# A change to a kernel

A Trainium2 kernel in Tile for eight cores. Each change is traced through the code before it is run; then its result is given, and at the end why.

## The inputs

From the reference program:

~~~python
D_MODEL = 1024
BATCH = 1
SEQ = 2048
DEPTH = 1
SSM_WIDTH = 512
SSM_GROUP = 16
SSM_GROUPS = SSM_WIDTH // SSM_GROUP
SSM_STATE = 64
ATT_HEADS = 8
ATT_HEAD_DIM = 64
ATT_WIDTH = ATT_HEADS * ATT_HEAD_DIM
KV_LATENT = 128
IDX_HEADS = 4
IDX_HEAD_DIM = 64
TOPK_MAX = 256
Q_BLOCK = 128
FFN_HIDDEN = ((-(-8 * D_MODEL // 3) + 255) // 256) * 256
IN_SIZES = (SSM_WIDTH, ATT_WIDTH, KV_LATENT, IDX_HEADS * IDX_HEAD_DIM, IDX_HEAD_DIM, IDX_HEADS, D_MODEL, D_MODEL)
D_IN = sum(IN_SIZES)
EPS = 1e-6
kernel_name = "hybrid_s5_dsa_swiglu_adaln"
~~~

The reference program's inputs, by name, type and shape, before any split over the cores:

~~~text
x: bfloat16 [1, 2048, 1024]
c: bfloat16 [1, 1024]
w_mod: bfloat16 [1, 1024, 6144]
b_mod: bfloat16 [1, 6144]
norm1_g: bfloat16 [1, 1024]
w_in: bfloat16 [1, 1024, 3524]
ssm_a_re: bfloat16 [1, 32, 64]
ssm_a_im: bfloat16 [1, 32, 64]
ssm_log_dt: bfloat16 [1, 32]
ssm_b_re: bfloat16 [1, 32, 64, 16]
ssm_b_im: bfloat16 [1, 32, 64, 16]
ssm_c_re: bfloat16 [1, 32, 16, 64]
ssm_c_im: bfloat16 [1, 32, 16, 64]
ssm_d: bfloat16 [1, 512]
w_ssm_glu: bfloat16 [1, 512, 2048]
b_ssm_glu: bfloat16 [1, 2048]
kv_norm_g: bfloat16 [1, 128]
idx_k_norm_g: bfloat16 [1, 64]
w_uk: bfloat16 [1, 128, 8, 64]
w_uv: bfloat16 [1, 128, 8, 64]
w_attn_proj: bfloat16 [1, 512, 1024]
w_out: bfloat16 [1, 1024, 1024]
norm2_g: bfloat16 [1, 1024]
w_ffn_gate: bfloat16 [1, 1024, 2816]
w_ffn_up: bfloat16 [1, 1024, 2816]
w_ffn_down: bfloat16 [1, 2816, 1024]
final_g: bfloat16 [1024]
~~~

## The kernel

This version passes the check below. Parts that the changes do not touch are left out, as marked.

~~~python
import math
import numpy as np
import concourse.bass as bass
from concourse import mybir
from concourse.replica_groups import PhysicalAddress, get_dma_mask_from_physical, logical_to_physical_core_id
F32 = mybir.dt.float32
BF16 = mybir.dt.bfloat16
F16 = mybir.dt.float16
ACT = mybir.ActivationFunctionType
OP = mybir.AluOpType
AX = mybir.AxisListType
CORES = ("core_a", "core_b", "hbm")
GROUPS = [list(range(8))]
EPS = 1e-6
NEG = -1.0e30
MAGIC = 12582912.0
TWO_PI = 2.0 * math.pi
D, HID, TOPK = 1024, 2816, 256
C_XS, C_Q, C_IX, C_GA = 0, 512, 1024, 1476
N_IX = 452
SPAN = 2.0 ** 13
DELTA = SPAN * 2.0 ** -31
QS = 256.0
NEG_S = -3.0 * SPAN
NIT = 16
NST = 8
NITA = 15
RING = 6
NPRE = 4
def input_shard_spec():
    return {
        "w_mod": (None, None, CORES),
        "b_mod": (None, CORES),
    }
def kernel(tc, ins, outs):
    nc = tc.nc
    out = outs[0]
    vec, act, pool, pe, sp = nc.vector, nc.scalar, nc.gpsimd, nc.tensor, nc.sync
    import contextlib
    st = contextlib.ExitStack()
    with st:
# ... lines 42 to 45 left out
        ring = st.enter_context(tc.sbuf_pool(name="ring", bufs=1))
        phase = contextlib.ExitStack()
        st.enter_context(phase)
        def newpool(name):
            phase.close()
            return phase.enter_context(tc.sbuf_pool(name=name, bufs=1, reuse_waits="tile"))
        er = newpool("er")
        ps = st.enter_context(tc.psum_pool(name="ps", bufs=4))
        pl = st.enter_context(tc.psum_pool(name="pl", bufs=2))
        def T(shape, dt, name, p=cst, **kw):
            return p.tile(list(shape), dt, name=name, **kw)
        def mmps(name="mm"):
            return ps.tile([128, 512], F32, name=name, tag="mm")
        def allgather(dst, src, stream=None):
            with tc.collective(replica_groups=GROUPS, shared_outs=[dst], sems=1, stream=stream) as cc:
                (r,) = cc.sems
                n = len(src.shape) - 1
                f = " ".join("abcd"[:n])
                inc = cc.remote_dma_broadcast_einops(dst, src, remote_sem=r, repeat=f"R p {f} -> S p R {f}")
                cc.wait_inc(r, inc, acquire=[dst])
        def alltoall(dst, src, stream=None):
            with tc.collective(replica_groups=GROUPS, shared_outs=[dst], sems=1, stream=stream) as cc:
                (r,) = cc.sems
                inc = cc.remote_dma_broadcast_einops(
                    dst, src, remote_sem=r, rearrange="R (S c) f -> S (R c) f", sizes={"S": 8, "R": 8})
                cc.wait_inc(r, inc, acquire=[dst])
        ET = mybir.EngineType
# ... lines 73 to 87 left out
        def wview(name, c0=None, c1=None):
            v = ins[name][0]
            if c0 is not None:
                v = v[:, c0:c1]
            return v.rearrange("(k p) n -> p k n", p=128)
# ... lines 93 to 109 left out
        def bcast(ap_1d, n, name):
            t = T([128, n], BF16, name)
            pool.dma_start(t[:], ap_1d.unsqueeze(0).broadcast_to([128, n]))
            return t
        gc = bcast(ins["kv_norm_g"][0], 128, "gc")
        gk = bcast(ins["idx_k_norm_g"][0], 64, "gk")
        idb = T([128, 128], BF16, "idb")
# ... lines 117 to 123 left out
        def rsqrt_pool(dst, src, w):
            pool.tensor_tensor(out=dst, in0=src, in1=mhalf[:, 0:w], op=OP.pow)
        tp = ps.tile([128, 512], BF16, name="tp", tag="mm")
# ... lines 127 to 154 left out
        for kh in range(2):
            pm = pl.tile([128, 1024], F32, name="pm", tag="pb")
# ... lines 157 to 161 left out
        tp2 = ps.tile([128, 512], BF16, name="tp2", tag="mm")
# ... lines 163 to 184 left out
        def wtile(name, shape, view, after=None):
            t = T(shape, BF16, name, ring, tag="w", bufs=RING)
            if after is not None:
                vec.tensor_copy(t[:, 0, 0:1], after)
            sp.dma_start(t[:], view)
            return t
        pidg = pool.partition_id()
        def mine(name, pat):
            v = ins[name][0].rearrange("(g s) " + pat + " -> s g " + pat, s=8)
            return v[bass.ds(pidg, 1)].rearrange("o g " + pat + " -> (o g) " + pat)
# ... lines 195 to 222 left out
        pts_ = [pl.tile([128, 1024], F32, name="pix", tag="pb") for _ in range(2)]
        trs = {}
        def xtrans(k):
            tx = mmps("tx")
            for k2 in range(2):
                for t in range(2):
                    pe.transpose(tx[:, 256 * k2 + 128 * t:256 * k2 + 128 * t + 128], xn[:, t, 128 * (k + k2):128 * (k + k2) + 128], idf[:])
                trs[k + k2] = tx[:, 256 * k2:256 * k2 + 256]
        def proj(k):
            for t in range(2):
                for i, u in enumerate((uh, ul)):
                    pe.matmul(pts_[t][:, 0:N_IX], lhsT=u[:, k, 128 * t:128 * t + 128], rhs=wix[:, k, :],
                              start=(k == 0 and i == 0), stop=(k == 7 and i == 1))
# ... lines 236 to 252 left out
        svt = ps.tile([128, 512], BF16, name="svt", tag="mm")
# ... lines 254 to 273 left out
        kth = ps.tile([128, 1024], F16, name="kth", tag="mm")
# ... lines 275 to 282 left out
        KT = T([128, 8, 256], F16, "KT", big, tag="KT")
# ... lines 284 to 286 left out
        cth = ps.tile([128, 1024], F16, name="cth", tag="mm")
# ... lines 288 to 292 left out
        cT = kv[:, :, 0:256]
        cN = kv[:, :, 256:512].rearrange("p r (t c) -> p r t c", t=2)
        xst = T([128, 4, 256], BF16, "xst", big, tag="xst")
        def xs_gen():
            for gp in range(2):
                px = mmps("px")
                for g2 in range(2):
                    g = 2 * gp + g2
                    for k in range(8):
                        pe.matmul(px[:, 256 * g2:256 * g2 + 256], lhsT=wxs[:, k, 128 * g:128 * g + 128], rhs=uh[:, k, :], start=(k == 0), stop=(k == 7))
                        if k % 2:
                            yield
                act.copy(xst[:, 2 * gp:2 * gp + 2, :].rearrange("p a b -> p (a b)"), px[:])
# ... lines 306 to 309 left out
        def q_ops(t):
# ... lines 311 to 315 left out
            def f3():
                vec.tensor_tensor(out=qlo[:], in0=qnb, in1=qh[:], op=OP.subtract)
                th = ps.tile([128, 1024], F16, name="thq", tag="mm")
                for h in range(4):
                    pe.transpose(th[:, 128 * h:128 * h + 128], qh[:, h].rearrange("p a b -> p (a b)"), idh[:])
                act.copy(qhT[:, :, 128 * t:128 * t + 128], th[:, 0:512].rearrange("p (h q) -> p h q", h=4))
                for h in range(4):
                    pe.transpose(th[:, 512 + 128 * h:640 + 128 * h], qlo[:, h].rearrange("p a b -> p (a b)"), idh[:])
                act.copy(qlT[:, :, 128 * t:128 * t + 128], th[:, 512:1024].rearrange("p (h q) -> p h q", h=4))
# ... lines 325 to 363 left out
        def low_edge():
            vec.tensor_scalar(wn[:], wrow[:], 0.0, None, op0=OP.min)
            vec.tensor_reduce(out=lo[:], in_=wn[:], axis=AX.X, op=OP.add)
            vec.tensor_scalar(lo[:], lo[:], gkm[:, 0:1], 8.02 * QS, op0=OP.mult, op1=OP.mult)
            vec.tensor_scalar(L0[:], lo[:], -(2.0 ** -10) * SPAN, None, op0=OP.add)
        md = newpool("md")
        def pt_(name, shape=(128, 4)):
            return T(list(shape), F32, name, md)
        def ptt(o, a, b, op):
            pool.tensor_tensor(out=o, in0=a, in1=b, op=op)
        def pts(o, a, s1, s2, o1, o2=None):
            if o2 is None:
                pool.tensor_scalar(o, a, s1, None, op0=o1)
            else:
                pool.tensor_scalar(o, a, s1, s2, op0=o1, op1=o2)
        are, aim = svec[:, 0:4], svec[:, 4:8]
# ... lines 380 to 399 left out
        NP = 9
# ... lines 401 to 405 left out
        def outer(o, v, w):
            ptt(o, v.unsqueeze(1).broadcast_to([128, 4, NP]), w.unsqueeze(2).broadcast_to([128, 4, NP]), OP.mult)
# ... lines 408 to 429 left out
        tiles = ((accA, 128, 1024), (accB, 256, 2048))
# ... lines 431 to 447 left out
        def tables():
            act.activation(mg[:], mg[:], ACT.Exp)
            act.activation(trg[:].rearrange("p a g n -> p (a g n)"), angf, ACT.Sin, scale=TWO_PI)
            act.activation(lb[:], lba[:], ACT.Sin, scale=TWO_PI)
# ... lines 452 to 454 left out
        def ctab(i):
            tcp = ps.tile([128, 512], BF16, name="tcp", tag="mm")
            pe.transpose(tcp[:, 0:64], crow[:, i].rearrange("p a b -> p (a b)"), idb[0:64, 0:64])
            act.copy(crt[:, i].rearrange("p g c -> p (g c)"), tcp[:, 0:64])
            act.mul(crn[:, i].rearrange("p g c -> p (g c)"), tcp[:, 0:64], -1.0)
# ... lines 460 to 470 left out
        accs = [a[:].rearrange("p r j -> p (r j)") for a in (accA, accB)]
        cst_t = lng
        jkA = T([128, 1024], BF16, "jkA", md, tag="rl", bufs=3)
        def tiny(name, w=1):
            return T([128, w], F32, name, sml, tag=name, bufs=2)
        def countA(neg_thr, name):
            c = tiny(name)
            act.activation(jkA[:], accs[0], ACT.Sign, bias=neg_thr, accum_out=c[:])
            return c
# ... lines 480 to 482 left out
        for hf in (0, 1):
# ... lines 484 to 486 left out
        for hf in range(2):
# ... lines 488 to 509 left out
        def bc16(a):
            return a.unsqueeze(2).broadcast_to([128, 4, 16])
        bbr = pt_("bbr", (128, 4, 16))
        bbi = pt_("bbi", (128, 4, 16))
# ... lines 514 to 520 left out
        WET = T([128, 4, 8, 16], BF16, "WET", md)
        WSWT = T([128, 4, 8, 16], BF16, "WSWT", md)
        WY = T([128, 4, 9, 16], BF16, "WY", md)
        WY2 = T([128, 4, 9, 16], BF16, "WY2", md)
        def pair(dst, n, terms, op):
            os_ = []
            for q, (kd, coef) in enumerate(terms):
                o = T([128, 4, 9, 16], F32, f"pr{q}", md, tag=f"pr{q}")
                ptt(o[:, :, 0:n, :], coef.unsqueeze(2).broadcast_to([128, 4, n, 16]),
                    trg[:, kd, :, 0:n].unsqueeze(3).broadcast_to([128, 4, n, 16]), OP.mult)
                os_.append(o[:, :, 0:n, :])
            ptt(dst[:], os_[0], os_[1], op)
        pair(WET, 8, ((0, bbr[:]), (1, bbi[:])), OP.subtract)
        X = T([128, 4, 256], BF16, "X", big, tag="X")
        alltoall(X[:].rearrange("p g j -> p (g j)"), xst[:].rearrange("p g j -> p (g j)"))
        pair(WSWT, 8, ((1, bbr[:]), (0, bbi[:])), OP.add)
        for hf in (0, 1):
            ptt(lng[:, hf], lng[:, hf], lnrs[hf][:], OP.subtract)
        pair(WY, 9, ((2, crt[:, 0]), (3, crt[:, 1])), OP.subtract)
        def f_cst():
            act.activation(cst_t[:], lng[:], ACT.Sin, scale=TWO_PI)
# ... lines 542 to 545 left out
        def countB(thr, name):
            c = tiny(name)
            vec.tensor_scalar(j16, y16, thr, None, op0=OP.is_ge, op1=OP.add, accum_out=c[:])
            return c
        wukT = T([128, 4, 128], BF16, "wukT", md, tag="dgd")
        qT = T([128, 4, 256], F16, "qT", md, tag="zc")
        qlat = T([128, 8, 256], F16, "qlat", big)
        qlv = qlat[:].rearrange("p (a b) j -> p a b j", b=2)
        def f_wuk():
            tw = ps.tile([128, 512], BF16, name="tw", tag="mm")
            for hp in range(4):
                pe.transpose(tw[:, 128 * hp:128 * hp + 128], wuk[:, 128 * hp:128 * hp + 128], idb[:])
            act.copy(wukT[:].rearrange("p a b -> p (a b)"), tw[:])
        def f_q(gp):
            pq = mmps("pq")
            for g2 in range(2):
                hp = 2 * gp + g2
                for k in range(8):
                    pe.matmul(pq[:, 256 * g2:256 * g2 + 256], lhsT=wq[:, k, 128 * hp:128 * hp + 128], rhs=uh[:, k, :],
                              start=(k == 0), stop=(k == 7))
            act.copy(qT[:, 2 * gp:2 * gp + 2, :].rearrange("p a b -> p (a b)"), pq[:])
        def f_ql(h2, hh):
            pa = mmps("pqa")
            for i in range(2):
                hp = 2 * hh + i
                pe.matmul(pa[:, 256 * i:256 * i + 256], lhsT=wukT[64 * h2:64 * h2 + 64, hp, :],
                          rhs=qT[64 * h2:64 * h2 + 64, hp, :], start=True, stop=True)
            act.mul(qlv[:, 2 * hh:2 * hh + 2, h2, :], pa[:].rearrange("p (a j) -> p a j", a=2), 0.125)
        sga = T([128, 8, 256], BF16, "sga", big, tag="qhl")
        sgb = T([128, 8, 256], BF16, "sgb", big)
        def f_gate(i, fp):
            dst = (sga, sgb)[i // 2]
            pg = mmps("pg")
            for f2 in range(2):
                for k in range(8):
                    c0 = 128 * (2 * fp + f2)
                    pe.matmul(pg[:, 256 * f2:256 * f2 + 256], lhsT=wg[i][:, k, c0:c0 + 128], rhs=uh[:, k, :],
                              start=(k == 0), stop=(k == 7))
            f0 = 4 * (i % 2) + 2 * fp
            act.activation(dst[:, f0:f0 + 2, :].rearrange("p a b -> p (a b)"), pg[:], ACT.Sigmoid)
        gbc = T([128, 3, D], BF16, "gbc", big)
        mrow = T([24, 128], BF16, "mrow")
        def f_row():
            tpm = ps.tile([128, 512], BF16, name="tpm", tag="mm")
            pe.transpose(tpm[0:24, 0:128], m24[:], idb[:])
            act.copy(mrow[:], tpm[0:24, 0:128])
        def f_gbc(i):
            pb_ = pl.tile([128, 1024], F32, name="pbc", tag="pb")
            for k in range(8):
                pe.matmul(pb_[:, 128 * k:128 * k + 128], lhsT=idb[0:24, 8 * i + k:8 * i + k + 1].broadcast_to([24, 128]),
                          rhs=mrow[:], start=True, stop=True)
            return pb_
        wes = {}
        def f_we(src, nm):
            dst = T([128, 4, 128], BF16, nm, md, tag="wsw" if nm == "WSW" else nm)
            wes[nm] = dst
            tt_ = ps.tile([128, 512], BF16, name="tt_", tag="mm")
            for g in range(4):
                pe.transpose(tt_[:, 128 * g:128 * g + 128], src[:, g].rearrange("p l c -> p (l c)"), idb[:])
            act.copy(dst[:].rearrange("p g m -> p (g m)"), tt_[:])
        ss = {}
        WT = T([128, 4, 128], BF16, "WT", md)
        def f_toep():
            fpad = T([128, 4, 240], BF16, "fpad", md)
            ypad = T([128, 4, 256], BF16, "ypad", md)
            ss["pads"] = (fpad, ypad)
            pair(WY2, 9, ((3, crn[:, 0]), (2, crn[:, 1])), OP.add)
            pool.memset(fpad[:], 0.0)
            pool.memset(ypad[:], 0.0)
            ss["dgd"] = dgd = T([128, 4, 128], BF16, "dgd", md, tag="dgd")
            for g in range(4):
                pts(dgd[:, g, :], idf[:], svec[:, 8 + g:9 + g], None, OP.mult)
            pool.tensor_copy(fpad[:, :, 112:128], WET[:, :, 7, :])
            pool.tensor_copy(ypad[:, :, 128:256], WY[:, :, 0:8, :].rearrange("p g l c -> p g (l c)"))
        def f_ptz():
            (fpad, ypad), dgd = ss["pads"], ss["dgd"]
            ptz = pl.tile([128, 1024], F32, name="ptz", tag="pb")
            for g in range(4):
                for l in range(8):
                    pe.matmul(ptz[:, 128 * g:128 * g + 128], lhsT=fpad[:, g, 112 - 16 * l:240 - 16 * l],
                              rhs=ypad[:, g, 128 - 16 * l:256 - 16 * l], start=(l == 0), stop=False)
                pe.matmul(ptz[:, 128 * g:128 * g + 128], lhsT=idb[:], rhs=dgd[:, g, :], start=False, stop=True)
            act.copy(WT[:].rearrange("p g m -> p (g m)"), ptz[:, 0:512])
        def f_ep(gp):
            if gp == 0:
# ... lines 631 to 634 left out
            for g2 in range(2):
                g = 2 * gp + g2
                pe.matmul(pe1[:, 256 * g2:256 * g2 + 256], lhsT=wes["WE"][:, g, :], rhs=X[:, g, :], start=True, stop=True)
                pe.matmul(pe2[:, 256 * g2:256 * g2 + 256], lhsT=wes["WSW"][:, g, :], rhs=X[:, g, :], start=True, stop=True)
            sl = slice(2 * gp, 2 * gp + 2)
            t1 = T([128, 512], F32, "t1", md, tag="rl", bufs=3)
# ... lines 641 to 644 left out
        def f_zs(gp):
            Ep, Zs = ss["Ep"], ss["Zs"]
            for g in (2 * gp, 2 * gp + 1):
                vec.tensor_tensor_scan(out=Zs[:, g, 1:256], data0=m8[:, g:g + 1].broadcast_to([128, 255]), data1=Ep[:, g, 0:255],
                                       initial=0.0, op0=OP.mult, op1=OP.add)
            if gp == 0:
                ss["zc"] = T([128, 4, 256], BF16, "zc", md, tag="zc")
                ss["zsn"] = T([128, 4, 256], BF16, "zsn", md, tag="zsn")
                pool.memset(ss["zc"][:, :, 0:1], 0.0)
                pool.memset(ss["zsn"][:, :, 0:1], 0.0)
            sl = slice(2 * gp, 2 * gp + 2)
            ptt(ss["zc"][:, sl, 1:256], Zs[:, sl, 1:256], CTt[:, sl, 0:255], OP.mult)
            ptt(ss["zsn"][:, sl, 1:256], Zs[:, sl, 1:256], STt[:, sl, 0:255], OP.mult)
        gy = T([128, 4, 256], BF16, "gy", big, tag="xst")
        def f_y(gp):
            py = mmps("py")
            for g2 in range(2):
                g = 2 * gp + g2
                o = py[:, 256 * g2:256 * g2 + 256]
                pe.matmul(o, lhsT=WT[:, g, :], rhs=X[:, g, :], start=True, stop=False)
                pe.matmul(o, lhsT=WY[:, g, 1:9, :].rearrange("p l c -> p (l c)"), rhs=ss["zc"][:, g, :], start=False, stop=False)
                pe.matmul(o, lhsT=WY2[:, g, 1:9, :].rearrange("p l c -> p (l c)"), rhs=ss["zsn"][:, g, :], start=False, stop=True)
            act.activation(gy[:, 2 * gp:2 * gp + 2, :].rearrange("p a b -> p (a b)"), py[:], ACT.Gelu_apprx_tanh)
        from functools import partial as P_
        fill = {0: [f_wuk, P_(f_q, 0)], 1: [P_(f_q, 1)], 2: [P_(f_we, WET, "WE"), P_(f_ql, 0, 0)],
                3: [P_(f_we, WSWT, "WSW"), P_(f_ql, 0, 1)], 4: [P_(f_ql, 1, 0), f_cst], 5: [P_(f_ep, 0), P_(f_ql, 1, 1)],
                6: [P_(f_ep, 1), f_toep], 7: [P_(f_gate, 0, 0)], 8: [P_(f_zs, 0), P_(f_gate, 0, 1)], 9: [P_(f_zs, 1), P_(f_gate, 1, 0)],
                10: [P_(f_gate, 1, 1)], 11: [P_(f_gate, 2, 0)], 12: [P_(f_gate, 2, 1), P_(f_gate, 3, 0)],
                13: [f_ptz, P_(f_gate, 3, 1)], 14: [P_(f_y, 0)], 15: [P_(f_y, 1), f_row]}
        tw_ = [dict(lo=L0[:, t:t + 1], cs=[]) for t in range(2)]
        nw = T([128, NIT + 1], F32, "nw", sml, bufs=1)
        ttA = tiny("ttA")
        def begin(t):
            z = tw_[t]
            z["hi"] = tiny(f"hi{t}")
            vec.tensor_scalar(z["hi"][:], z["lo"], SPAN, None, op0=OP.add)
            ms = []
            for e in range(2):
                m, n_ = tiny(f"m{t}{e}"), tiny(f"n{t}{e}")
                vec.tensor_scalar(m[:], z["cs"][e][:], cuts[t], NEG, op0=OP.is_lt, op1=OP.mult)
                vec.tensor_scalar(n_[:], z["cs"][e][:], cuts[t], -NEG, op0=OP.is_ge, op1=OP.mult)
                ms.append((m, n_))
            for e, edge in enumerate(edges):
                l2, h2 = tiny(f"l{t}{e}"), tiny(f"h{t}{e}")
                vec.tensor_scalar(l2[:], ms[e][0][:], edge, z["lo"], op0=OP.add, op1=OP.max)
                vec.tensor_scalar(h2[:], ms[e][1][:], edge, z["hi"][:, 0:1], op0=OP.add, op1=OP.min)
                z["lo"], z["hi"] = l2[:], h2
            z["wd"] = tiny(f"wd{t}")
            vec.tensor_tensor(out=z["wd"][:], in0=z["hi"][:], in1=z["lo"], op=OP.subtract)
            z["wt"] = T([128, NIT + 1], F32, f"wt{t}", sml, bufs=1)
            vec.tensor_scalar(z["wt"][:], pw2[:], z["wd"][:, 0:1], 0.5, op0=OP.mult, op1=OP.mult)
        vec.tensor_copy(y16, accs[1])
        tw_[0]["cs"] = csA
        tw_[1]["cs"] = [countB(edges[e], f"pd{e}") for e in range(2)]
# ... lines 699 to 705 left out
        def stepA():
            i = itA[0]
            itA[0] += 1
            nt = state[0][0]
            c = countA(nt[:, 0:1], "cA")
            sg_ = tiny("sgA")
            act.activation(sg_[:], c[:], ACT.Sign, bias=ncut[:, 0:1])
            state[0][2] = sg_
            if i + 1 < NITA:
                n2 = tiny("ntA")
                act.activation(n2[:], sg_[:], ACT.Identity, scale=nw[:, i + 1:i + 2], bias=nt[:, 0:1])
                state[0][0] = n2
        for i in range(NIT):
            tt, wt = state[1]
            ib = i % NST
            ix = ib if ib == NST - 1 else ib + 1
            c = countB(tt, "cB")
            dl = tiny("dlB")
# ... lines 724 to 727 left out
            if ib == NST - 1:
                th_ = tiny("thB")
                vec.tensor_scalar(th_[:], tn[:], wt[:, ib:ib + 1], None, op0=OP.add)
                if loB is None:
                    ta = tiny("taB")
                    vec.scalar_tensor_tensor(out=ta[:], in0=tn[:], scalar=-1.0, in1=th_[:], op0=OP.mult, op1=OP.max)
# ... lines 734 to 736 left out
                l2 = tiny("l2B")
                if loB is None:
                    vec.tensor_tensor(out=l2[:], in0=tn[:], in1=fz[:], op=OP.subtract)
                else:
                    vec.scalar_tensor_tensor(out=l2[:], in0=tn[:], scalar=fz[:, 0:1], in1=loB, op0=OP.subtract, op1=OP.add)
                w2 = tiny("w2B")
                vec.scalar_tensor_tensor(out=w2[:], in0=fz[:], scalar=2.0, in1=wt[:, ib:ib + 1], op0=OP.mult, op1=OP.add)
                if i + 1 < NIT:
                    wt = T([128, NIT + 1], F32, "wtB", sml, bufs=1)
                    vec.tensor_scalar(wt[:], pw2[:], w2[:, 0:1], 0.5, op0=OP.mult, op1=OP.mult)
                    loB = l2[:]
                    vec.tensor_scalar(y16, accs[1], loB, None, op0=OP.subtract)
                    state[1] = [wt[:, 0:1], wt]
                else:
                    state[1] = [l2, w2]
            if i == 0:
# ... lines 753 to 755 left out
                state[0] = [ttA, tw_[0]["wt"], None]
            elif i <= NITA - 2:
                stepA()
            for fn in fill.get(i, ()):
                fn()
        mbA = T([128, 1024], BF16, "mbA", big)
        mbB = T([128, 2048], BF16, "mbB", big)
        mbs = (mbA, mbB)
        def finish(t):
            tot = 1024 * (t + 1)
            if t == 0:
                sgh = tiny("sgh")
                vec.tensor_scalar(sgh[:], state[0][2][:], -1.0, 0.5, op0=OP.add, op1=OP.mult)
                loA = tiny("loA")
                vec.scalar_tensor_tensor(out=loA[:], in0=sgh[:], scalar=state[0][1][:, NITA - 1:NITA], in1=state[0][0][:],
                                         op0=OP.mult, op1=OP.subtract)
                state[0] = [loA, state[0][1][:, NITA - 1:NITA]]
            lo, wd_ = state[t]
            nhi = tiny(f"nhi{t}")
            vec.tensor_scalar(nhi[:], lo[:], -1.0, wd_[:, 0:1], op0=OP.mult, op1=OP.subtract)
            hi = tiny(f"hi{t}")
            vec.tensor_tensor(out=hi[:], in0=lo[:], in1=wd_[:, 0:1], op=OP.add)
            low = tiny(f"low{t}")
            vec.scalar_tensor_tensor(out=low[:], in0=wd_[:, 0:1], scalar=-0.5, in1=lo[:], op0=OP.mult, op1=OP.add)
            c = tiny(f"ch{t}", t + 1)
            for i in range(t + 1):
                act.activation(jkA[:], accs[t][:, 1024 * i:1024 * i + 1024], ACT.Sign, bias=nhi[:, 0:1], accum_out=c[:, i:i + 1])
            eng = (pool, vec)[t]
            y = wide if t == 1 else T([128, 1024], F32, "yA", big, tag="KT")
            eng.tensor_scalar(y[:], accs[t], hi[:, 0:1], NEG, op0=OP.is_ge, op1=OP.mult)
            eng.tensor_tensor(out=y[:], in0=y[:], in1=accs[t], op=OP.add)
            yield
            v9 = tiny(f"v9{t}", 9)
            vec.memset(v9[:, 8:9], NEG)
            vec.max(out=v9[:, 0:8], in_=y[:])
            yield
            rk = tiny(f"rk{t}")
            vec.tensor_scalar(rk[:], c[:, 0:1], -1.0, 2.0 * TOPK - 2.5 - tot, op0=OP.mult, op1=OP.add)
            if t == 1:
                vec.tensor_tensor(out=rk[:], in0=rk[:], in1=c[:, 1:2], op=OP.subtract)
            vec.tensor_scalar(rk[:], rk[:], 16.0, None, op0=OP.min)
            yield
            oh = tiny(f"oh{t}", 9)
            vec.tensor_scalar(oh[:], idx9[:], rk[:, 0:1], None, op0=OP.subtract)
            yield
            vec.tensor_tensor(out=oh[:], in0=oh[:], in1=oh[:], op=OP.mult)
            yield
            vec.scalar_tensor_tensor(out=oh[:], in0=oh[:], scalar=1.0, in1=v9[:], op0=OP.is_lt, op1=OP.mult)
            yield
            thr = tiny(f"thr{t}")
            vec.tensor_reduce(out=thr[:], in_=oh[:], axis=AX.X, op=OP.add)
            yield
            vec.tensor_tensor(out=thr[:], in0=thr[:], in1=low[:], op=OP.max)
            vec.tensor_scalar(mbs[t][:], accs[t], thr[:, 0:1], NEG, op0=OP.is_lt, op1=OP.mult)
        warm = tiny("warm")
        act.activation(warm[:], mhalf[:, 0:1], ACT.Exp)
        finB = finish(1)
        next(finB)
        wglu = [wtile(f"wglu{i}", [128, 2, 2048], wview("w_ssm_glu")[:, 2 * i:2 * i + 2, :]) for i in range(2)]
        wap = wtile("wap", [128, 4, 1024], wview("w_attn_proj"))
        wo = [wtile(f"wo{i}", [128, 4, 1024], wview("w_out")[:, 4 * i:4 * i + 4, :]) for i in range(2)]
        GY = T([128, 4, 256], BF16, "GY", big, tag="X")
        alltoall(GY[:].rearrange("p g j -> p (g j)"), gy[:].rearrange("p g j -> p (g j)"))
        yss = T([128, 8, 256], BF16, "yss", big)
        hb = T([128, 8], F32, "hb")
        pool.tensor_scalar(hb[:], pvec[:, 38:46], 0.5, None, op0=OP.mult)
        def glu(f):
            pv = mmps("pv")
            for half in range(2):
                for g in range(4):
                    c0 = 1024 * half + 128 * f
                    pe.matmul(pv[:, 256 * half:256 * half + 256], lhsT=wglu[g // 2][:, g % 2, c0:c0 + 128], rhs=GY[:, g, :],
                              start=(g == 0), stop=(g == 3))
            sg = T([128, 256], F32, "sg", wk, tag="w", bufs=11)
            act.activation(sg[:], pv[:, 256:512], ACT.Tanh, scale=0.5, bias=hb[:, f:f + 1])
            sv = T([128, 256], F32, "sv", wk, tag="w", bufs=11)
            act.activation(sv[:], pv[:, 0:256], ACT.Identity, bias=pvec[:, 30 + f:31 + f])
            pool.tensor_scalar(sg[:], sg[:], 0.5, 0.5, op0=OP.mult, op1=OP.add)
            pool.tensor_tensor(out=sv[:], in0=sg[:], in1=sv[:], op=OP.mult)
            pool.tensor_tensor(out=yss[:, f, :], in0=sv[:], in1=sga[:, f, :], op=OP.mult)
        stepA()
        stepA()
        for f in range(8):
            glu(f)
        while itA[0] < NITA:
            stepA()
        for _ in finB:
            pass
        finA = finish(0)
        next(finA)
        at = newpool("at")
        attT = T([128, 4, 256], BF16, "attT", big)
        heads = [(t, h) for t in (1, 0) for h in range(8)]
        hs = [{} for _ in heads]
        pairs, oTs = {}, {}
        def a_logits(n):
            t, h = heads[n]
            w = (128, 256)[t]
            rsl = 512 // w
            hs[n]["pb"] = []
            for hf in range(t + 1):
                pb = pl.tile([128, 1024], F32, name="pb", tag="pb")
                for q2 in range(2):
                    r0 = (hf * 2 + q2) * rsl
                    pe.matmul(pb[:, 512 * q2:512 * q2 + 512], lhsT=qlat[:, h, 128 * t:128 * t + 128],
                              rhs=cT[:, r0:r0 + rsl, 0:w], start=True, stop=True)
                hs[n]["pb"].append(pb)
        def a_mask(n):
            t, h = heads[n]
            ng = T([128, 2048], F32, "ng", at, tag="ng", bufs=2)
            m0 = -NEG
            for hf, pb in enumerate(hs[n]["pb"]):
                m1 = T([128, 1], F32, "m1", sml, tag="m1", bufs=6)
                vec.tensor_tensor_reduce(out=ng[:, 1024 * hf:1024 * hf + 1024], in0=pb[:], in1=mbs[t][:, 1024 * hf:1024 * hf + 1024],
                                         scale=-1.0, scalar=m0, op0=OP.add, op1=OP.min, accum_out=m1[:])
                m0 = m1[:, 0:1]
            hs[n].update(ng=ng, m=m0)
        def a_exp(n):
            t, h = heads[n]
            tot = 1024 * (t + 1)
            if n % 2 == 0:
                pairs[n // 2] = dict(Z=T([128, 2], F32, "Z", sml, tag="Z", bufs=3), PT=T([128, 16, 2, 128], F16, "PT", at, tag="PT", bufs=2))
            P = T([128, 2048], F16, "P", at, tag="P", bufs=2)
            act.activation(P[:, 0:tot], hs[n]["ng"][:, 0:tot], ACT.Exp, scale=-1.0, bias=hs[n]["m"],
                           accum_out=pairs[n // 2]["Z"][:, n % 2:n % 2 + 1])
            hs[n]["P"] = P
        def a_trans(n):
            t, h = heads[n]
            hs[n]["tr"] = []
            for k8 in range(t + 1):
                tr = ps.tile([128, 8, 128], F16, name="tr", tag="mm")
                for j in range(8):
                    pe.transpose(tr[:, j, :], hs[n]["P"][:, 1024 * k8 + 128 * j:1024 * k8 + 128 * j + 128], idh[:])
                hs[n]["tr"].append(tr)
        def a_evict(n):
            t, h = heads[n]
            for k8, tr in enumerate(hs[n]["tr"]):
                o = pairs[n // 2]["PT"][:, 8 * k8:8 * k8 + 8, n % 2, :]
                if (k8 if t == 1 else n % 2) == 0:
                    vec.tensor_copy(o, tr[:])
                else:
                    act.copy(o, tr[:])
        def a_sums(p):
            z = pairs[p]
            vec.reciprocal(z["Z"][:], z["Z"][:])
            dgz = T([128, 2, 128], F16, "dgz", sml)
            for i in range(2):
                pool.tensor_scalar(dgz[:, i, :], idh[:], z["Z"][:, i:i + 1], None, op0=OP.mult)
            z["dgz"] = dgz
        def a_bcast(p):
            z = pairs[p]
            z["pz"] = pz = mmps("pz")
            pe.matmul(pz[:, 0:256], lhsT=ones_h[:], rhs=z["dgz"][:].rearrange("p h q -> p (h q)"), start=True, stop=True)
            z["zb"] = T([128, 256], F32, "zb", at, tag="zb", bufs=2)
        def a_zcopy(p):
            z = pairs[p]
            act.copy(z["zb"][:], z["pz"][:, 0:256])
        def a_values(p):
            t = heads[2 * p][0]
            z = pairs[p]
            nkt = 8 * (t + 1)
            z["po"] = po = mmps("po")
            for kt in range(nkt):
                cw = cN[:, kt, 0, :] if t == 0 else cN[:, kt // 2, kt % 2, :]
                pe.matmul(po[:, 0:256], lhsT=cw, rhs=z["PT"][:, kt].rearrange("p h q -> p (h q)"), start=(kt == 0), stop=(kt == nkt - 1))
        def a_scale(p):
            t = heads[2 * p][0]
            z = pairs[p]
            if t not in oTs:
                oTs[t] = T([128, 8, 128], F16, "oT", at, tag="oT", bufs=2)
            zb = z["zb"]
            h0 = heads[2 * p][1]
            vec.tensor_tensor(out=oTs[t][:, h0:h0 + 2, :].rearrange("p h q -> p (h q)"), in0=z["po"][:, 0:256], in1=zb[:], op=OP.mult)
        def a_out(t):
            pu = mmps("pu")
            for h in range(8):
                pe.matmul(pu[64 * (h % 2):64 * (h % 2) + 64, 128 * (h // 2):128 * (h // 2) + 128],
                          lhsT=wuv[:, 64 * h:64 * h + 64], rhs=oTs[t][:, h, :], start=True, stop=True)
            act.copy(attT[:, :, 128 * t:128 * t + 128], pu[:].rearrange("p (a q) -> p a q", a=4))
        mg_ = T([128, 8, 256], BF16, "mrg", at)
        h = T([128, 2, D], F32, "h", big, tag="accB")
        u2s = [T([128, 4, 256], BF16, "u2a", big, tag="KT"), T([128, 4, 256], BF16, "u2b", big, tag="qhl")]
        def u2(k, c0, c1):
            return u2s[k // 4][:, k % 4, c0:c1]
        ms = {}
        def f32tmp():
            return T([128, 1024], F32, "tg", at, tag="tg")
        def m_pp(t):
            ms["pp"] = pp = pl.tile([128, 1024], F32, name="pp", tag="pb")
            for f in range(8):
                for k in range(4):
                    pe.matmul(pp[:, 128 * f:128 * f + 128], lhsT=wap[:, k, 128 * f:128 * f + 128], rhs=attT[:, k, 128 * t:128 * t + 128],
                              start=(k == 0), stop=(k == 3))
        def m_mix(t, parts, eng):
            tmp = f32tmp()
            n = 8 // parts
            for i in range(parts):
                fs = slice(n * i, n * i + n)
                ts_ = slice(128 * t, 128 * t + 128)
                v = tmp[:].rearrange("p (f q) -> p f q", f=8)[:, fs]
                vec.tensor_tensor(out=v, in0=ms["pp"][:].rearrange("p (f q) -> p f q", f=8)[:, fs], in1=sgb[:, fs, ts_], op=OP.mult)
                eng.tensor_tensor(out=mg_[:, fs, ts_], in0=v, in1=yss[:, fs, ts_], op=OP.add)
        def m_wo(t, c0, c1):
            if c0 == 0:
                ms["pw"] = pl.tile([128, 1024], F32, name="pw", tag="pb")
            for k in range(8):
                pe.matmul(ms["pw"][:, c0:c1], lhsT=mg_[:, k, 128 * t:128 * t + 128],
                          rhs=wo[k // 4][:, k % 4, c0:c1], start=(k == 0), stop=(k == 7))
        def m_res(t, c0, c1):
            if c0 == 0:
                ms["tg"] = f32tmp()
                ms["v"] = T([128, 2], F32, "r2v", sml, tag=f"r2v{t}")
            cs = slice(c0, c1)
            vec.tensor_tensor(out=ms["tg"][:, cs], in0=ms["pw"][:, cs], in1=gbc[:, 0, cs], op=OP.mult)
            vec.tensor_tensor(out=h[:, t, cs], in0=ms["tg"][:, cs], in1=x_sb[:, t, cs], op=OP.add)
        def m_sq(t, q, c0, c1):
            sqh = T([128, 768], BF16, "sqh", at, tag="sqh")
            act.activation(sqh[:, 0:c1 - c0], h[:, t, c0:c1], ACT.Square, scale=D ** -0.5, accum_out=ms["v"][:, q:q + 1])
        def m_norm(t):
            v = ms["v"]
            vec.tensor_scalar(v[:, 0:1], v[:, 0:1], v[:, 1:2], EPS, op0=OP.add, op1=OP.add)
            r = T([128, 1], F32, "r2", sml, tag=f"r2r{t}")
            rsqrt_pool(r[:], v[:, 0:1], 1)
            hn = T([128, D], BF16, "hn", at, tag="hn", bufs=2)
            vec.tensor_scalar(hn[:], h[:, t, :], r[:, 0:1], None, op0=OP.mult)
            ms["hn"] = hn
        def m_u2t(t):
            ms["tu"] = []
            for a in range(2):
                tu = ps.tile([128, 512], BF16, name="tu", tag="mm")
                for k in range(4):
                    pe.transpose(tu[:, 128 * k:128 * k + 128], ms["hn"][:, 512 * a + 128 * k:512 * a + 128 * k + 128], idb[:])
                ms["tu"].append(tu)
        def m_u2e(t):
            for k in range(8):
                o, i_ = u2(k, 128 * t, 128 * t + 128), ms["tu"][k // 4][:, 128 * (k % 4):128 * (k % 4) + 128]
                if k >= 4:
                    act.activation(o, i_, ACT.Identity, scale=a2[:, k:k + 1], bias=shift2[:, k:k + 1])
                else:
                    vec.tensor_scalar(o, i_, a2[:, k:k + 1], shift2[:, k:k + 1], op0=OP.mult, op1=OP.add)
        def gup(ch):
            w = T([128, 2, 8, 256], BF16, "wgu", ring, tag="w", bufs=RING)
            sp.dma_start(w[:, 0], wgv[:, :, 256 * ch:256 * ch + 256])
            sp.dma_start(w[:, 1], wuv_[:, :, 256 * ch:256 * ch + 256])
            return w
        wgu = []
        def gcopy(i):
            act.copy(gbc[:, i, :], ms["pbc"][:])
        def pe_late(n):
            if n in (8, 9):
                ms["pbc"] = f_gbc(n - 8)
            elif n == 10:
                m_pp(1)
            elif n in (12, 13):
                m_wo(1, 512 * (n - 12), 512 * (n - 12) + 512)
            elif n == 15:
                ms["pbc"] = f_gbc(2)
        def dve_late(n):
            if n == 11:
                m_mix(1, 1, pool)
            elif n in (13, 14):
                m_res(1, 512 * (n - 13), 512 * (n - 13) + 512)
            elif n == 16:
                m_norm(1)
        def act_late(n):
            if n in (9, 10):
                gcopy(n - 9)
            elif n in (14, 15):
                m_sq(1, n - 14, 512 * (n - 14), 512 * (n - 14) + 512)
            elif n == 16:
                gcopy(2)
        a_logits(0)
        a_mask(0)
        a_logits(1)
        for n in range(17):
            if n >= 4 and n % 2 == 0:
                a_zcopy(n // 2 - 2)
            if n < 16:
                a_exp(n)
            act_late(n)
            if 0 < n < 17:
                a_evict(n - 1)
            if n >= 4 and n % 2 == 0:
                a_scale(n // 2 - 2)
            if n >= 2 and n % 2 == 0 and n < 17:
                a_sums(n // 2 - 1)
            if n == 10:
                a_out(1)
            if n + 1 < 16:
                a_mask(n + 1)
            dve_late(n)
            if 4 <= n <= 6:
                for _ in range(n // 2):
                    next(finA, None)
            if n < 16:
                a_trans(n)
            if n + 2 < 16:
                a_logits(n + 2)
            pe_late(n)
            if n >= 2 and n % 2 == 0 and n < 17:
                a_values(n // 2 - 1)
                a_bcast(n // 2 - 1)
            if n in (9, 10, 11):
                wgu.append(gup(n - 9))
        a_zcopy(7)
        a_scale(7)
        hid1 = T([128, 2 * NPRE, 128], BF16, "hid1", big, tag="xst")
        def ffn1(i):
            pf = mmps("pf")
            for q in range(2):
                for k in range(8):
                    pe.matmul(pf[:, 128 * q:128 * q + 128], lhsT=wgu[i // 2][:, q, k, 128 * (i % 2):128 * (i % 2) + 128],
                              rhs=u2(k, 128, 256), start=(k == 0), stop=(k == 7))
            sl_ = T([128, 256], F32, "sl_", wk, tag="w", bufs=11)
            act.activation(sl_[:, 0:128], pf[:, 0:128], ACT.Silu)
            act.copy(sl_[:, 128:256], pf[:, 128:256])
            pool.tensor_tensor(out=hid1[:, i, :], in0=sl_[:, 0:128], in1=sl_[:, 128:256], op=OP.mult)
        m_u2t(1)
        a_out(0)
        m_u2e(1)
        m_pp(0)
        wgu.append(gup(3))
        m_mix(0, 2, vec)
        ffn1(0)
        ffn1(1)
        m_wo(0, 0, 512)
        m_res(0, 0, 512)
        m_wo(0, 512, 768)
        m_res(0, 512, 768)
        m_sq(0, 0, 0, 768)
        m_wo(0, 768, 1024)
        m_res(0, 768, 1024)
        m_sq(0, 1, 768, 1024)
        m_norm(0)
        ffn1(2)
# ... lines 1091 to 1101 left out
        for ch in range(11):
            wg_ = wgu[ch] if ch < NPRE else gup(ch)
            c1 = 128 if ch < NPRE else 256
            for i2 in range(2):
                pf = mmps("pf")
# ... lines 1107 to 1114 left out
        for i in range(6):
            kn_ = 4 if i < 5 else 2
            w = T([128, 4, D], BF16, "wd", ring, tag="w", bufs=RING)
            sp.dma_start(w[:, 0:kn_], wdv[:, 4 * i:4 * i + kn_, :])
            wd.append(w)
        ov = out[0].rearrange("(t j l) d -> j t l d", l=8, j=128)
        cols = [[(0, 512), (512, 1024)], [(0, 512), (512, 768), (768, 1024)]]
        osz = [512, 256]
        pds = [[], []]
        for t in range(2):
            for c0, c1 in cols[t]:
                pd = mmps("pd")
                pds[t].append(pd)
                for k in range(22):
                    pe.matmul(pd[:, 0:c1 - c0], lhsT=hid1[:, k, :] if t == 1 and k < 2 * NPRE else hid[:, k, 128 * t:128 * t + 128],
                              rhs=wd[k // 4][:, k % 4, c0:c1], start=(k == 0), stop=(k == 21))
        def tail(t, ob):
            hf = T([128, D], F32, "hf", lt, tag="hf", bufs=2)
            sqt = T([128, 768], BF16, "sqt", lt)
            v = T([128, 2], F32, "r3v", sml, tag=f"r3v{t}")
            n = len(cols[t])
            for i, (c0, c1) in enumerate(cols[t]):
                cs = slice(c0, c1)
                tmp = T([128, 512], F32, "tgl", lt, bufs=2)
                vec.tensor_tensor(out=tmp[:, 0:c1 - c0], in0=pds[t][i][:, 0:c1 - c0], in1=gbc[:, 1, cs], op=OP.mult)
                vec.tensor_tensor(out=h[:, t, cs], in0=tmp[:, 0:c1 - c0], in1=h[:, t, cs], op=OP.add)
                if i >= n - 2:
                    a = 0 if i == n - 2 else c0
                    act.activation(sqt[:, 0:c1 - a], h[:, t, a:c1], ACT.Square, scale=D ** -0.5, accum_out=v[:, i - n + 2:i - n + 3])
                (vec if i == n - 1 else pool).tensor_tensor(out=hf[:, cs], in0=h[:, t, cs], in1=gbc[:, 2, cs], op=OP.mult)
            vec.tensor_scalar(v[:, 0:1], v[:, 0:1], v[:, 1:2], EPS, op0=OP.add, op1=OP.add)
            r = T([128, 1], F32, "r3", sml, tag=f"r3r{t}")
            rsqrt_pool(r[:], v[:, 0:1], 1)
            for i, o in enumerate(ob):
                src = hf[:, osz[t] * i:osz[t] * i + osz[t]]
                if i % 2:
                    act.activation(o[:], src, ACT.Copy, scale=r[:, 0:1])
                else:
                    vec.tensor_scalar(o[:], src, r[:, 0:1], None, op0=OP.mult)
        recs = [T([128, D // osz[t], 7, osz[t]], BF16, f"rec{t}", lt) for t in range(2)]
        obs = [[T([128, osz[t]], BF16, f"ob{t}{q}", lt) for q in range(D // osz[t])] for t in range(2)]
        def phys(arm, r):
            return logical_to_physical_core_id(arm.logical - arm.logical % 8 + r, arm.node_id_4)
        with tc.collective(replica_groups=GROUPS, shared_outs=[r_[:] for r_ in recs], sems=6) as cc:
            for t in range(2):
# ... lines 1160 to 1180 left out
~~~

## The check

Each version is built for the chip and then run in the instruction-level simulator with its race detector on. The run must end, and the outputs must be finite and agree with the reference within bounds. A version can fail by a data race, a semaphore race, a deadlock, NaN or inf, wrong values, a read of memory that it has not written, or a refusal by the build. The simulator fills memory that was never written with NaN and refuses most reads of bytes that still belong to an earlier tile. Tile gives a tile its slot at its first write; tiles of one tag take their slots in the order in which the code first writes them, while other ready work may be reordered; a deadlock over slots is found when the kernel is built. The race detector takes semaphore waits and drains, with what follows from them, as order. Queue order serves between TensorE's matmuls and transposes, except in the row-tile case below; on another engine it does not order a compute instruction's write after an earlier compute instruction's read, whatever the distance. It also counts as data races, when nothing orders them, two engines on one PSUM bank and 32-partition quadrant, reads included; two matmuls from different row tiles of one tiling mode into one bank and quadrant; and two Pool instructions in which different Q7 cores both read or both write the same 16 partitions, the cores being counted from each operand's start partition. A wait on an engine's compute instruction covers its earlier compute instructions. Most reads of SBUF or PSUM bytes last written under another tensor's name are refused, padding included.

## Change 1, to the kernel above

~~~diff
--- before.py
+++ after.py
@@ -589,12 +589,9 @@
             tpm = ps.tile([128, 512], BF16, name="tpm", tag="mm")
             pe.transpose(tpm[0:24, 0:128], m24[:], idb[:])
             act.copy(mrow[:], tpm[0:24, 0:128])
-        def f_gbc(i):
-            pb_ = pl.tile([128, 1024], F32, name="pbc", tag="pb")
-            for k in range(8):
-                pe.matmul(pb_[:, 128 * k:128 * k + 128], lhsT=idb[0:24, 8 * i + k:8 * i + k + 1].broadcast_to([24, 128]),
-                          rhs=mrow[:], start=True, stop=True)
-            return pb_
+            scr = nc.dram_tensor("gate_rows", [3, D], BF16).ap()
+            sp.dma_start(scr.rearrange("i (k p) -> (i k) p", p=128), mrow[:])
+            sp.dma_start(gbc[:], scr.unsqueeze(0).broadcast_to([128, 3, D]))
         wes = {}
         def f_we(src, nm):
             dst = T([128, 4, 128], BF16, nm, md, tag="wsw" if nm == "WSW" else nm)
@@ -666,11 +663,11 @@
                 pe.matmul(o, lhsT=WY2[:, g, 1:9, :].rearrange("p l c -> p (l c)"), rhs=ss["zsn"][:, g, :], start=False, stop=True)
             act.activation(gy[:, 2 * gp:2 * gp + 2, :].rearrange("p a b -> p (a b)"), py[:], ACT.Gelu_apprx_tanh)
         from functools import partial as P_
-        fill = {0: [f_wuk, P_(f_q, 0)], 1: [P_(f_q, 1)], 2: [P_(f_we, WET, "WE"), P_(f_ql, 0, 0)],
+        fill = {0: [f_row, f_wuk, P_(f_q, 0)], 1: [P_(f_q, 1)], 2: [P_(f_we, WET, "WE"), P_(f_ql, 0, 0)],
                 3: [P_(f_we, WSWT, "WSW"), P_(f_ql, 0, 1)], 4: [P_(f_ql, 1, 0), f_cst], 5: [P_(f_ep, 0), P_(f_ql, 1, 1)],
                 6: [P_(f_ep, 1), f_toep], 7: [P_(f_gate, 0, 0)], 8: [P_(f_zs, 0), P_(f_gate, 0, 1)], 9: [P_(f_zs, 1), P_(f_gate, 1, 0)],
                 10: [P_(f_gate, 1, 1)], 11: [P_(f_gate, 2, 0)], 12: [P_(f_gate, 2, 1), P_(f_gate, 3, 0)],
-                13: [f_ptz, P_(f_gate, 3, 1)], 14: [P_(f_y, 0)], 15: [P_(f_y, 1), f_row]}
+                13: [f_ptz, P_(f_gate, 3, 1)], 14: [P_(f_y, 0)], 15: [P_(f_y, 1)]}
         tw_ = [dict(lo=L0[:, t:t + 1], cs=[]) for t in range(2)]
         nw = T([128, NIT + 1], F32, "nw", sml, bufs=1)
         ttA = tiny("ttA")
@@ -778,13 +775,20 @@
             low = tiny(f"low{t}")
             vec.scalar_tensor_tensor(out=low[:], in0=wd_[:, 0:1], scalar=-0.5, in1=lo[:], op0=OP.mult, op1=OP.add)
             c = tiny(f"ch{t}", t + 1)
-            for i in range(t + 1):
-                act.activation(jkA[:], accs[t][:, 1024 * i:1024 * i + 1024], ACT.Sign, bias=nhi[:, 0:1], accum_out=c[:, i:i + 1])
+            def counts():
+                jk = jkA if t == 1 else T([128, 1024], BF16, "jkC", at, tag="hn", bufs=2)
+                for i in range(t + 1):
+                    act.activation(jk[:], accs[t][:, 1024 * i:1024 * i + 1024], ACT.Sign, bias=nhi[:, 0:1], accum_out=c[:, i:i + 1])
+            if t == 1:
+                counts()
             eng = (pool, vec)[t]
             y = wide if t == 1 else T([128, 1024], F32, "yA", big, tag="KT")
             eng.tensor_scalar(y[:], accs[t], hi[:, 0:1], NEG, op0=OP.is_ge, op1=OP.mult)
             eng.tensor_tensor(out=y[:], in0=y[:], in1=accs[t], op=OP.add)
             yield
+            if t == 0:
+                counts()
+                yield
             v9 = tiny(f"v9{t}", 9)
             vec.memset(v9[:, 8:9], NEG)
             vec.max(out=v9[:, 0:8], in_=y[:])
@@ -833,33 +837,35 @@
             pool.tensor_scalar(sg[:], sg[:], 0.5, 0.5, op0=OP.mult, op1=OP.add)
             pool.tensor_tensor(out=sv[:], in0=sg[:], in1=sv[:], op=OP.mult)
             pool.tensor_tensor(out=yss[:, f, :], in0=sv[:], in1=sga[:, f, :], op=OP.mult)
+        def logits_half(n, hf):
+            t, h = heads[n]
+            w = (128, 256)[t]
+            rsl = 512 // w
+            pb = pl.tile([128, 1024], F32, name="pb", tag="pb")
+            for q2 in range(2):
+                r0 = (hf * 2 + q2) * rsl
+                pe.matmul(pb[:, 512 * q2:512 * q2 + 512], lhsT=qlat[:, h, 128 * t:128 * t + 128],
+                          rhs=cT[:, r0:r0 + rsl, 0:w], start=True, stop=True)
+            hs[n].setdefault("pb", []).append(pb)
+        heads = [(t, h) for t in (1, 0) for h in range(8)]
+        hs = [{} for _ in heads]
+        logits_half(0, 0)
+        logits_half(0, 1)
         stepA()
         stepA()
-        for f in range(8):
-            glu(f)
         while itA[0] < NITA:
             stepA()
+        for f in range(4):
+            glu(f)
         for _ in finB:
             pass
         finA = finish(0)
         next(finA)
+        for f in range(4, 8):
+            glu(f)
         at = newpool("at")
         attT = T([128, 4, 256], BF16, "attT", big)
-        heads = [(t, h) for t in (1, 0) for h in range(8)]
-        hs = [{} for _ in heads]
         pairs, oTs = {}, {}
-        def a_logits(n):
-            t, h = heads[n]
-            w = (128, 256)[t]
-            rsl = 512 // w
-            hs[n]["pb"] = []
-            for hf in range(t + 1):
-                pb = pl.tile([128, 1024], F32, name="pb", tag="pb")
-                for q2 in range(2):
-                    r0 = (hf * 2 + q2) * rsl
-                    pe.matmul(pb[:, 512 * q2:512 * q2 + 512], lhsT=qlat[:, h, 128 * t:128 * t + 128],
-                              rhs=cT[:, r0:r0 + rsl, 0:w], start=True, stop=True)
-                hs[n]["pb"].append(pb)
         def a_mask(n):
             t, h = heads[n]
             ng = T([128, 2048], F32, "ng", at, tag="ng", bufs=2)
@@ -999,66 +1005,57 @@
             sp.dma_start(w[:, 1], wuv_[:, :, 256 * ch:256 * ch + 256])
             return w
         wgu = []
-        def gcopy(i):
-            act.copy(gbc[:, i, :], ms["pbc"][:])
-        def pe_late(n):
-            if n in (8, 9):
-                ms["pbc"] = f_gbc(n - 8)
-            elif n == 10:
+        def pe_late(s):
+            if s == 12:
                 m_pp(1)
-            elif n in (12, 13):
-                m_wo(1, 512 * (n - 12), 512 * (n - 12) + 512)
-            elif n == 15:
-                ms["pbc"] = f_gbc(2)
-        def dve_late(n):
-            if n == 11:
+            elif s in (15, 16):
+                m_wo(1, 512 * (s - 15), 512 * (s - 15) + 512)
+        def dve_late(s):
+            if s == 13:
                 m_mix(1, 1, pool)
-            elif n in (13, 14):
-                m_res(1, 512 * (n - 13), 512 * (n - 13) + 512)
-            elif n == 16:
+            elif s in (16, 17):
+                m_res(1, 512 * (s - 16), 512 * (s - 16) + 512)
+            elif s == 18:
                 m_norm(1)
-        def act_late(n):
-            if n in (9, 10):
-                gcopy(n - 9)
-            elif n in (14, 15):
-                m_sq(1, n - 14, 512 * (n - 14), 512 * (n - 14) + 512)
-            elif n == 16:
-                gcopy(2)
-        a_logits(0)
-        a_mask(0)
-        a_logits(1)
-        for n in range(17):
-            if n >= 4 and n % 2 == 0:
-                a_zcopy(n // 2 - 2)
-            if n < 16:
-                a_exp(n)
-            act_late(n)
-            if 0 < n < 17:
-                a_evict(n - 1)
-            if n >= 4 and n % 2 == 0:
-                a_scale(n // 2 - 2)
-            if n >= 2 and n % 2 == 0 and n < 17:
-                a_sums(n // 2 - 1)
-            if n == 10:
+        def act_late(s):
+            if s in (16, 17):
+                m_sq(1, s - 16, 512 * (s - 16), 512 * (s - 16) + 512)
+        for s in range(20):
+            p = s // 2 - 2 if s % 2 == 0 and 4 <= s < 20 else None
+            if s == 12:
                 a_out(1)
-            if n + 1 < 16:
-                a_mask(n + 1)
-            dve_late(n)
-            if 4 <= n <= 6:
-                for _ in range(n // 2):
+            if s < 16:
+                a_mask(s)
+            if 1 <= s <= 16:
+                a_exp(s - 1)
+            if s == 1:
+                next(finA)
+            if 2 <= s <= 17:
+                a_trans(s - 2)
+            if p is not None:
+                a_bcast(p)
+            if s + 1 < 16:
+                logits_half(s + 1, 0)
+            if p is not None:
+                a_values(p)
+            if s + 1 < 8:
+                logits_half(s + 1, 1)
+            pe_late(s)
+            if p is not None:
+                a_zcopy(p)
+            if s % 2 == 1 and 5 <= s:
+                a_scale((s - 5) // 2)
+            if s % 2 == 1 and 3 <= s <= 17:
+                a_sums((s - 3) // 2)
+            if 4 <= s <= 7:
+                for _ in range((1, 2, 2, 2)[s - 4]):
                     next(finA, None)
-            if n < 16:
-                a_trans(n)
-            if n + 2 < 16:
-                a_logits(n + 2)
-            pe_late(n)
-            if n >= 2 and n % 2 == 0 and n < 17:
-                a_values(n // 2 - 1)
-                a_bcast(n // 2 - 1)
-            if n in (9, 10, 11):
-                wgu.append(gup(n - 9))
-        a_zcopy(7)
-        a_scale(7)
+            if 2 <= s <= 17:
+                a_evict(s - 2)
+            dve_late(s)
+            act_late(s)
+            if s in (9, 10, 11):
+                wgu.append(gup(s - 9))
         hid1 = T([128, 2 * NPRE, 128], BF16, "hid1", big, tag="xst")
         def ffn1(i):
             pf = mmps("pf")
~~~

### Trace

1. The diff in order.
   - `f_row` gains a DRAM tensor `scr` [3,1024] and two SP DMAs; `f_gbc` goes.
   - `fill` moves `f_row` from i=15 to i=0.
   - `finish` splits its Sign counts into `counts()`. For t=0 these run after the first yield, into `jkC`, tag "hn" of pool `at`.
   - `logits_half` replaces `a_logits`; head 0 is issued before the last `stepA` calls. `glu` is split 4 + 4 around `finB` and the start of `finA`.
   - `gcopy` and the `pbc` uses go. The attention loop is re-staged to s = 0..19, touching `pl` "pb" (2 slots), `ps` "mm" (4 slots), and tags ng, P, PT, Z, zb, oT.

2. Gate values. `mrow` is [24,128], the transpose of `m24`. Formerly `idb[0:24, 8*i+k]` selected row 8i+k into columns 128k of gate i. Now `"i (k p) -> (i k) p"` sends row 8i+k to scr[i, 128k..128k+127], which is the same layout. The read repeats a source over 128 partitions, and the DMA page of the Trainium skill allows a repeating source. All types are BF16, so the SP queue makes no cast. `gbc[:]` is wholly written, 128×3×1024.

3. Is the second DMA ordered after the first? They share the DRAM bytes of `scr`, and the same queue would not order them: the Trainium skill, on DMA, requires a wait on the first DMA's completion semaphore. No wait is printed, so the order must come from Tile's generated dependencies. Tile generates all semaphores from recorded accesses, and both accesses name one tensor through `scr`. That tensor is not a pool tile, however, and no printed line shows whether its accesses are recorded. This remains the one open risk; nothing printed shows the edge missing.

4. Does `f_row` run too early at i=0? `m24` is written in left-out lines. `f_row` is called inside the loop after all the set-up, and the left-out part of that loop (724-755) handles thresholds. `tpm` is copied out at once, so the "mm" ring moves on. `gbc` has its own tag in `big`, and its first reader is `m_res` at s=16, so the earlier first write displaces nothing. Removing `gcopy` removes only ACT writes; `m_res` and `tail` now depend on the DMA write to the `gbc` tile, which is tracked.

5. "pb" slots before the loop. Each `pl` tile is 4 KiB, two banks; two slots use 4 banks and `ps` the other 4. `logits_half(0,0)` and `(0,1)` take both slots. The last earlier user, `ptz`, is copied out at i=13. Between these matmuls and `a_mask(0)` come `stepA`, `glu` (tag "mm") and the finish steps, none in `pl`. Nothing can wait on a held slot there.

6. "pb" slots in the loop. At s=0 `a_mask(0)` reads both halves, then head 1 refills both. At s=7, `s+1 < 8` fails, so head 8 (t=0) gets one half, matching `range(t+1)`. At s=12: pb13, then `pp`. At s=13 `a_mask(13)` frees pb13, pb14 takes that slot, and `m_mix` then reads `pp`. At s=14 pb15 takes the slot of `pp`, whose reader was emitted at s=13. At s=15 `pw` takes pb14's slot. `m_res` reads columns 0:512 at s=16 and 512:1024 at s=17, after their matmuls. No cycle.

7. "mm" ring. At s=4: `tr`, `tr` (head 2), `pz`, `po`. `pz` is copied at s=4, both `tr` are evicted at s=4, and `po` is scaled at s=5. At s=5: two `tr` reuse two of the slots freed by the readers of s=4, and are evicted at s=5. At s=6: two `tr` take places already read by emitted instructions. At s=12: `pu` is copied immediately, then one `tr`, `pz` and `po`. At s=18: `pz` and `po` for p=7, scaled at s=19 with (19-5)//2 = 7. After that come `tu`, `tu`, `pu`. Every reader that frees a slot precedes the next first write.

8. Pair timing, p=0. `a_exp(0)` and `a_exp(1)` run at s=1,2; `a_sums(0)` at s=3; `a_bcast(0)` at s=4. `a_evict(0)` and `a_evict(1)` run at s=2,3, and `a_values(0)` reads PT at s=4. `a_zcopy(0)` is s=4 and `a_scale(0)` s=5. PT(2) is first written at s=6, after PT(0) was read at s=4, so two buffers serve. ng(n) is written at s=n and read at s=n+1; P(n) is written at n+1 and read at n+2. Z, with three buffers, also closes.

9. `a_out(1)` at s=12 needs pairs 0..3. `a_scale(3)` is at s=11, before it. `m_pp(1)` follows at s=12. For t=0 `a_out(0)` is after the loop, after s=19.

10. The generator for t=0 has pieces y; counts; v9/max; rk; oh; square; select; thr; mask. The first `next` runs y, s=1 runs counts, and s=4..7 run 1+2+2+2 = 7, which makes nine. The mask `mbA` is therefore emitted at s=7, before `a_mask(8)`. The last `next` carries a default, so the generator's end raises nothing.

11. Is `at` bound when `counts` uses it? `next(finA)` before `newpool("at")` runs only y; `counts` runs at s=1, after the assignment. `jkC` is 2 KiB per partition, the size of `hn`, so the tag does not grow. `jkC` is written at s=1, `hn` at s=18; nothing reads `jkC`, so no stale name is read. Its bytes may overlie `md` tiles; under `reuse_waits="tile"` Tile still adds the wait for those. `jkA` stays in use for t=1 only, before `md` closes.

12. Remaining tags. `yA` (tag KT) is read by `vec.max` at s=4 and `u2a` comes after the loop. `h` (tag accB) is first written at s=16, after `finB` drained its reads of `accs[1]`. `glu(4..7)` still precedes `gup(0)` at s=9, so the ring slots of `wglu` fall free. `m_sq` at s=16,17 follows `m_res`, and `m_norm` at s=18 follows both. Pool touches no PSUM in the new order.

13. Weighing: slots, values and stages all close. The riskiest new access is the broadcast read of `scr`, which rests on both DMAs naming one tensor under Tile's generated semaphores. If that dependency were not recorded, a DRAM race would come first and on every schedule. The printed lines give no definite failure, so a pass is forecast with that reservation.

Verdict before the run: it passes the check (chance of passing: 62 in 100).

### Result

The version passed the check.

## Why change 1 passed

A near version deadlocked:

~~~text
concourse.bass_interp.DeadlockException: Deadlock detected!
Tile pb_1653 (needed by I-1654, InstMatmult from kernel.py::846) is waiting for a slot of tag 'pb' (without tag= or offset=, a tile's tag is its name) of pool 'pl' (bufs=2); all of that tag's slots are held by pb_1466, pb_1469.
Tile wgu_2408 (needed by I-2409, InstDMACopy from kernel.py::1003) is waiting for a slot of tag 'w' of pool 'ring' (bufs=6); all of that tag's slots are held by wap_1452, wgu_2031, wgu_2073, wgu_2101, wo0_1454, wo1_1456.
If the tiles on a line above must be live at the same time, raise bufs= for their tag or give some of them another tag.
[cut]
~~~

From that version to this one:

~~~diff
--- before.py
+++ after.py
@@ -777,6 +777,7 @@
             c = tiny(f"ch{t}", t + 1)
             def counts():
+                jk = jkA if t == 1 else T([128, 1024], BF16, "jkC", at, tag="hn", bufs=2)
                 for i in range(t + 1):
-                    act.activation(jkA[:], accs[t][:, 1024 * i:1024 * i + 1024], ACT.Sign, bias=nhi[:, 0:1], accum_out=c[:, i:i + 1])
+                    act.activation(jk[:], accs[t][:, 1024 * i:1024 * i + 1024], ACT.Sign, bias=nhi[:, 0:1], accum_out=c[:, i:i + 1])
             if t == 1:
                 counts()
~~~

The easiest place to break was the scratch of the t = 0 Sign counts. The change moves that call past `at = newpool("at")`; `newpool` runs `phase.close()` and opens `at` with `reuse_waits="tile"`, so an `at` tile placed over an old `md` tile waits for it to be released. `jkA` belongs to `md` (tag "rl"). The near version still wrote `jkA` in `counts()`, which runs at s = 1, after `a_mask(0)` and `a_exp(0)` had already asked for `ng` and `P` in `at`. A tile of the closed pool thus had a later access than tiles that replace it.

The near run's message fits. `pb_1653` waits because `pb_1466` and `pb_1469` stay held, likely head 0's two halves, whose only reader is `a_mask(0)`; that mask likely could not obtain its `at` tile. The `wgu_2408` line is likely downstream. The message names neither `jkA` nor `ng`, and the exact pair is not shown.

The line `jk = jkA if t == 1 else T([128, 1024], BF16, "jkC", at, tag="hn", bufs=2)` keeps every late write in the open pool. For t = 1, `counts()` and all `countA` calls come before `newpool("at")`. The pre-change kernel was protected because `next(finA)` ran the t = 0 counts before that line. The rule comes from the code and, indirectly, the message.

On a chip. No chip run of this version is shown, and a pass in the simulator leaves that open.

The trace in hindsight. Step 11 decides: it sees that `jkC` lives in `at` and that reuse waits apply, but it treats this as a routine check and never says that a `jkA` write at s = 1, behind `a_exp(0)`, would deadlock. Step 13 instead ranks the `scr` read as riskiest. Step 11 is false in "`jkA` stays in use for t=1 only": `countA` writes it too, in every `stepA`, all before `md` closes. The slot walks of steps 5, 6 and 8 and the nine pieces of step 10 recount correctly. Step 3's doubt is settled for the simulator: no race was reported between the two `scr` DMAs. Step 4 rested on left-out lines for `m24`.

To carry over. When a deferred generator or closure is moved past a change of pool phase, check every tile that it still writes: one from the closed pool can hold back tiles of the new pool that were asked for earlier.
